# A change to a kernel

A Trainium2 kernel in Tile. Each change is traced through the code before it is run; then its result is given, and at the end why.

## The inputs

From the reference program:

~~~python
D_MODEL = 1024
BATCH = 1
SEQ = 512
DEPTH = 1
DEC_BATCH = 8
DEC_SEQ = 4
PAST_LEN = 4096
PAGE_SIZE = 128
PLE_DIM = 256
D_FF = 2816
EPS = 1e-6
SSD_HEADS = 16
SSD_HEADDIM = 64
SSD_DINNER = SSD_HEADS * SSD_HEADDIM
SSD_STATE = 128
SSD_GROUPS = 2
CONV_W = 4
SSD_CHUNK = 128
CONV_DIM = SSD_DINNER + 2 * SSD_GROUPS * SSD_STATE
HG_HEADS = 8
HG_DK = 128
HG_DV = 128
HG_WIDTH = HG_HEADS * HG_DV
HG_CHUNK = 16
D_MIX = SSD_DINNER + HG_WIDTH
D_IN_PROJ = SSD_DINNER + CONV_DIM + SSD_HEADS + 2 * HG_HEADS * HG_DK + 2 * HG_WIDTH
kernel_name = "hymba_ssd_hgrn2_macaron_step"
_drawn_inputs = setup_inputs
def setup_inputs(seed: int = 0) -> dict:
    key = jax.random.key(seed)
    ks = iter(jax.random.split(key, 40))
    f32 = jnp.float32
    nrm = lambda shape, s: jax.random.normal(next(ks), shape, f32) * s
    gain = lambda shape: 1.0 + nrm(shape, 0.02)
    dt0 = jnp.exp(jax.random.uniform(next(ks), (DEPTH, SSD_HEADS), f32, np.log(1e-3), np.log(1e-1)))
    return {
        "x_prompt": nrm((BATCH, SEQ, D_MODEL), 1.0),
        "x_sample": nrm((DEC_BATCH, DEC_SEQ, D_MODEL), 1.0),
        "state_conv": nrm((DEPTH, DEC_BATCH, CONV_W - 1, CONV_DIM), 1.0),
        "state_ssm": nrm((DEPTH, DEC_BATCH, SSD_HEADS, SSD_HEADDIM, SSD_STATE), 0.1),
        "state_hgrn": nrm((DEPTH, DEC_BATCH, HG_HEADS, HG_DK, HG_DV), 0.3),
        "p_prompt": nrm((DEPTH, BATCH, SEQ, PLE_DIM), 1.0),
        "p_sample": nrm((DEPTH, DEC_BATCH, DEC_SEQ, PLE_DIM), 1.0),
        "norm_ffn1": gain((DEPTH, D_MODEL)),
        "w_ffn1_up": nrm((DEPTH, D_MODEL, 2 * D_FF), D_MODEL ** -0.5),
        "w_ffn1_down": nrm((DEPTH, D_FF, D_MODEL), D_FF ** -0.5),
        "norm_mix": gain((DEPTH, D_MODEL)),
        "w_in": nrm((DEPTH, D_MODEL, D_IN_PROJ), D_MODEL ** -0.5),
        "conv_w": nrm((DEPTH, CONV_W, CONV_DIM), CONV_W ** -0.5),
        "conv_b": nrm((DEPTH, CONV_DIM), 0.02),
        "dt_bias": dt0 + jnp.log(-jnp.expm1(-dt0)),
        "a_log": jnp.log(jax.random.uniform(next(ks), (DEPTH, SSD_HEADS), f32, 1.0, 16.0)),
        "d_skip": gain((DEPTH, SSD_HEADS)),
        "ssd_norm": gain((DEPTH, SSD_DINNER)),
        "hg_lb_logits": nrm((DEPTH + 1, HG_HEADS * HG_DK), 0.1),
        "hg_norm": gain((DEPTH, HG_WIDTH)),
        "w_out": nrm((DEPTH, D_MIX, D_MODEL), D_MIX ** -0.5),
        "norm_ffn2": gain((DEPTH, D_MODEL)),
        "w_ffn2_up": nrm((DEPTH, D_MODEL, 2 * D_FF), D_MODEL ** -0.5),
        "w_ffn2_down": nrm((DEPTH, D_FF, D_MODEL), D_FF ** -0.5),
        "norm_ple": gain((DEPTH, D_MODEL)),
        "w_ple_gate": nrm((DEPTH, D_MODEL, D_MODEL), D_MODEL ** -0.5),
        "w_ple_proj": nrm((DEPTH, PLE_DIM, D_MODEL), PLE_DIM ** -0.5),
        "ple_post_norm": gain((DEPTH, D_MODEL)),
        "norm_final": gain((D_MODEL,)),
    }
def setup_inputs(seed=0):
    import zlib
    import numpy as np
    out = dict(_drawn_inputs(seed))
    spreads = {}
    factors = {'norm_ffn1': 4.821,
     'd_skip': 38.844,
     'ssd_norm': 28.65,
     'hg_norm': 46.838,
     'norm_ffn2': 8.0,
     'norm_ple': 64.0,
     'ple_post_norm': 64.0,
     'norm_final': 7.473}
    for name, (base, spread) in spreads.items():
        noise = np.random.default_rng([zlib.crc32(name.encode()), seed]).standard_normal(out[name].shape)
        drawn = base * np.exp(spread * noise) if base else spread * noise
        out[name] = __import__('jax').numpy.asarray(drawn.astype(out[name].dtype))
    for name, factor in factors.items():
        out[name] = (out[name] * factor).astype(out[name].dtype)
    return out
~~~

## The kernel

This version passes the check below. Parts that the changes do not touch are left out, as marked.

~~~python
from contextlib import ExitStack
import numpy as np
import concourse.bass as bass
import concourse.tile as tile
from concourse import mybir
from concourse._compat import with_exitstack
F32 = mybir.dt.float32
F32R = mybir.dt.float32r
AF = mybir.ActivationFunctionType
ALU = mybir.AluOpType
PSUM = bass.MemoryType.PSUM
DRAM = bass.MemoryType.DRAM
P = 128
T = 544
TP = 512
TS_ = 32
HN = 272
NB = 8
KD = 8
NFF = 22
NH = 8
EPS = 1e-6
VEC = {}
# ... lines 24 to 29 left out
NVEC = _o
CST = {}
# ... lines 32 to 36 left out
NCST = _o
@with_exitstack
def body(ctx, tc, xT, pT, hconv, hssm, hhg, vecs, csts, scanm, w1u, w1d, w_in, w_dt, w_o, w2u, w2d, w_pg, w_pp,
         y_o, conv_o, ssmp_o, hgp_o, ssms_o, hgs_o):
    nc = tc.nc
    V, A, G, PE = nc.vector, nc.scalar, nc.gpsimd, nc.tensor
    def tt(out, a, b, op, eng=None):
        (eng or V).tensor_tensor(out=out, in0=a, in1=b, op=op)
    def stt(out, a, s, b, op0, op1):
        V.scalar_tensor_tensor(out=out, in0=a, scalar=s, in1=b, op0=op0, op1=op1)
    def ts(out, a, s1, op0, s2=None, op1=None, eng=None):
        if s2 is None:
            (eng or V).tensor_scalar(out=out, in0=a, scalar1=s1, scalar2=None, op0=op0)
        else:
            (eng or V).tensor_scalar(out=out, in0=a, scalar1=s1, scalar2=s2, op0=op0, op1=op1)
    def act(out, in_, f, scale=1.0, bias=0.0):
        A.activation(out=out, in_=in_, func=f, scale=scale, bias=bias)
    def f32(t):
        return t.bitcast(F32)
    const = ctx.enter_context(tc.tile_pool(name="const", bufs=1))
    xwp = ctx.enter_context(tc.tile_pool(name="xwp", bufs=1))
    wp = ctx.enter_context(tc.tile_pool(name="wp", bufs=3))
    dram = ctx.enter_context(tc.tile_pool(name="dram", bufs=1, space=DRAM))
    cst = const.tile([P, NCST], F32, name="cst")
    vec = const.tile([P, NVEC], F32, name="vec")
    ones = const.tile([P, P], F32, name="ones")
    epsc = const.tile([P, 1], F32, name="epsc")
    nc.sync.dma_start(vec, vecs)
    G.memset(ones, 1.0)
    G.memset(epsc, EPS)
    def vc(name, i):
        o = VEC[name][0] + i
        return vec[:, o:o + 1]
    def vs(name, a=0, b=None):
        o, w = VEC[name]
        return vec[:, o + a:o + (w if b is None else b)]
    def cs(name):
        o, w = CST[name]
        return cst[:, o:o + w]
    big = ctx.enter_context(tc.tile_pool(name="big", bufs=2, space=PSUM))
    sm = ctx.enter_context(tc.tile_pool(name="sm", bufs=4, space=PSUM))
    def small():
        return sm.tile([P, 512], F32, name="ps_s", tag="s")
    def slab(src, n=KD):
        raw = wp.tile([P, 8, P], F32, name="wraw", tag="wraw")
        hi = wp.tile([P, 8, P], F32R, name="whi", tag="whi")
        lo = wp.tile([P, 8, P], F32R, name="wlo", tag="wlo")
        nc.sync.dma_start(raw[:, :n], src)
        A.copy(hi[:, :n], raw[:, :n])
        tt(lo[:, :n], raw[:, :n], f32(hi[:, :n]), ALU.subtract)
        return hi, lo
    def mm6(ps, whi, wlo, xhi, xlo, start, stop, m=P):
        seq = ((whi, xhi), (whi, xlo), (wlo, xhi))
        for n, (w, x) in enumerate(seq):
            for hf in range(2):
                PE.matmul(ps[:m, hf, :HN], w, x[:, hf * HN:(hf + 1) * HN], start=start and n == 0,
                          stop=stop and n == 2)
    def h2(t):
        return t.rearrange("p (a b) -> p a b", a=2)
    def new_xw(tag):
        return xwp.tile([P, T], F32R, name=tag, tag="xw", bufs=16)
    def split(src, scale):
        hi = new_xw("xwh")
        lo = new_xw("xwl")
        act(hi, src, AF.Copy, scale=scale)
        stt(lo, src, scale, f32(hi), ALU.mult, ALU.subtract)
        return hi, lo
    def inv_rms(out, srcs, n):
        for hf in range(2):
            sl = slice(hf * HN, (hf + 1) * HN)
            ps = small()
            for i, src in enumerate(srcs):
                PE.matmul(ps[:, :HN], ones, src[:, sl], start=i == 0, stop=i == len(srcs) - 1)
            act(out[:, sl], ps[:, :HN], AF.Sqrt, scale=1.0 / n, bias=epsc)
        V.reciprocal(out, out)
    def rms_prep(xs, nname, sqp):
        xw = []
        acc = None
        for k in range(KD):
            xw.append(split(xs[k], vc(nname, k)))
            sq = sqp.tile([P, T], F32, name="sq", tag="sq" if k else "sqa", bufs=2 if k else 1)
            act(sq, xs[k], AF.Square)
            if acc is None:
                acc = sq
            else:
                tt(acc, acc, sq, ALU.add, eng=G if k < 6 else V)
        return xw, acc
    def rms_r(acc):
        r = xwp.tile([P, T], F32, name="r", tag="r", bufs=2)
        inv_rms(r, [acc], 1024)
        return r
    def ffn(xs, nname, wu, wd, fp):
# ... lines 129 to 131 left out
        for j in range(NFF):
            pss = []
            for q in range(2):
                hi, lo = slab(wu[2 * j + q])
                ps = big.tile([P, 2, 512], F32, name="ps_up", tag="big")
# ... lines 137 to 140 left out
                t = fp.tile([P, T], F32, name="ft", tag="ft", bufs=4)
# ... lines 142 to 146 left out
            hh = fp.tile([P, T], F32R, name="hh", tag="h", bufs=44)
            hl = fp.tile([P, T], F32R, name="hl", tag="h", bufs=44)
# ... lines 149 to 151 left out
        for m in range(KD):
            ps = big.tile([P, 2, 512], F32, name="ps_dn", tag="big")
# ... lines 154 to 160 left out
    x_sp = dram.tile([KD, P, T], F32, name="x_sp")
    acs_d = dram.tile([5, 16, P], F32, name="acs_d")
    with tc.tile_pool(name="f1", bufs=1, reuse_waits="tile") as fp:
        xs = []
        for k in range(KD):
            t = fp.tile([P, T], F32, name=f"x{k}")
            nc.scalar.dma_start(t, xT[k])
            xs.append(t)
        nc.sync.dma_start(cst, csts)
        ffn(xs, "n_f1", w1u, w1d, fp)
        for k in range(KD):
            nc.scalar.dma_start(x_sp[k], xs[k])
        xw, acc = rms_prep(xs, "n_mix", fp)
        r = rms_r(acc)
    with tc.tile_pool(name="ma", bufs=28, reuse_waits="tile") as ap:
        def ring(nm, dt=F32):
            return ap.tile([P, T], dt, name=nm, tag="a")
        def proj(src):
            hi, lo = slab(src)
            ps = big.tile([P, 2, 512], F32, name="ps_in", tag="big")
            for k in range(KD):
                mm6(ps, hi[:, k], lo[:, k], xw[k][0], xw[k][1], k == 0, k == KD - 1)
            return ps
        cT = [ring(f"cT{m}") for m in range(12)]
        zs = [ring(f"zs{m}") for m in range(8)]
        with tc.tile_pool(name="ssd", bufs=1, reuse_waits="tile") as sp:
            hist = sp.tile([P, 12, 24], F32, name="hist")
            nc.scalar.dma_start(hist, hconv)
            ncv = sp.tile([P, 12, 27], F32, name="ncv")
            SO = 3 + TP
            for m in range(12):
                ps = proj(w_in[m])
                cin = sp.tile([P, SO + 7 * NB], F32, name="cin", bufs=2)
# ... lines 194 to 202 left out
                L = SO + 7 * NB - 3
                ca = sp.tile([P, SO + 7 * NB], F32, name="ca", bufs=2)
# ... lines 205 to 211 left out
            draw = sp.tile([P, KD, 16], F32, name="draw")
            dhi = sp.tile([P, KD, 16], F32R, name="dhi")
            dlo = sp.tile([P, KD, 16], F32R, name="dlo")
# ... lines 215 to 217 left out
            ps = big.tile([P, 2, 512], F32, name="ps_dt", tag="big")
            for k in range(KD):
                mm6(ps, dhi[:, k], dlo[:, k], xw[k][0], xw[k][1], k == 0, k == KD - 1, m=16)
            dtf = sp.tile([16, T], F32, name="dtf")
# ... lines 222 to 226 left out
            dx = sp.tile([P, 80], F32, name="dx")
            G.memset(dx[:, 64:80], 0.0)
            tt(dx[:, :64], pt[:, :64], vs("dtb", 0, 64), ALU.add)
            tt(dx[:TS_, 64:80], pt[:TS_, 64:80], vs("dtb", 64, 80)[:TS_], ALU.add)
            d1 = sp.tile([P, 80], F32, name="d1")
            d2 = sp.tile([P, 80], F32, name="d2")
            dq = sp.tile([P, 80], F32, name="dq")
            dt_ = sp.tile([P, 80], F32, name="dt_")
            stt(d1, dx, -1.0, dx, ALU.mult, ALU.min)
            act(d1, d1, AF.Exp)
            ts(d2, d1, 2.0, ALU.add)
            V.reciprocal(d2, d2)
            tt(d1, d1, d2, ALU.mult)
            tt(d2, d1, d1, ALU.mult)
            ts(dq, d2, 1.0 / 19, ALU.mult)
            for n in range(17, 1, -2):
                stt(dq, dq, 1.0 / n, d2, ALU.add, ALU.mult)
            stt(dq, dq, 1.0, d1, ALU.add, ALU.mult)
            ts(dq, dq, 2.0, ALU.mult)
            stt(dt_, dx, 0.0, dq, ALU.max, ALU.add)
            av = sp.tile([P, 80], F32, name="av")
            act(av, vs("alog"), AF.Exp)
            da = sp.tile([P, 80], F32, name="da")
            stt(da, av, -1.0, dt_, ALU.mult, ALU.mult)
            pa = small()
            PE.matmul(pa[:, 0:64], cs("triu"), da[:, 0:64], start=True, stop=True)
            PE.matmul(pa[:TS_, 64:80], cs("btri")[:TS_], da[:TS_, 64:80], start=True, stop=True)
            PE.matmul(pa[:, 80:144], cs("stril"), da[:, 0:64], start=True, stop=True)
            PE.matmul(pa[:TS_, 144:160], cs("bstril")[:TS_], da[:TS_, 64:80], start=True, stop=True)
            PE.matmul(pa[:, 160:224], ones, da[:, 0:64], start=True, stop=True)
            dam = sp.tile([TS_, NB, 16], F32, name="dam")
            tt(dam, da[:TS_, 64:80].unsqueeze(1).to_broadcast([TS_, NB, 16]),
               cs("bmask")[:TS_].unsqueeze(2).to_broadcast([TS_, NB, 16]), ALU.mult)
            PE.matmul(pa[:, 224:352], ones[:TS_], dam.rearrange("p a b -> p (a b)"), start=True, stop=True)
            acs = sp.tile([P, 80], F32, name="acs")
            V.tensor_copy(acs[:, :64], pa[:, :64])
            V.tensor_copy(acs[:TS_, 64:80], pa[:TS_, 64:80])
            din = sp.tile([P, 80], F32, name="din")
            act(din[:, :64], pa[:, :64], AF.Exp)
            act(din[:TS_, 64:80], pa[:TS_, 64:80], AF.Exp)
            dend = sp.tile([P, 80], F32, name="dend")
            act(dend[:, :64], pa[:, 80:144], AF.Exp)
            act(dend[:TS_, 64:80], pa[:TS_, 144:160], AF.Exp)
            cdk = sp.tile([P, 192], F32, name="cdk")
            act(cdk, pa[:, 160:352], AF.Exp)
            pr = small()
            prs = small()
            for c in range(4):
                PE.matmul(pr[:16, c * P:(c + 1) * P], da[:, 16 * c:16 * c + 16], cs("triu"), start=True, stop=True)
            PE.matmul(prs[:16, :TS_], da[:TS_, 64:80], cs("btri")[:TS_], start=True, stop=True)
            acr = sp.tile([16, T], F32, name="acr")
            V.tensor_copy(acr[:, :TP], pr[:16])
            V.tensor_copy(acr[:, TP:], prs[:16, :TS_])
            nc.sync.dma_start(acs_d[0:4].rearrange("c h t -> h c t"), acr[:, :TP].rearrange("p (c t) -> p c t", t=P))
            nc.sync.dma_start(acs_d[4][:, :TS_], acr[:, TP:])
            St = [None, None]
            def bc3(t, o, n, w, rows=P):
                return t[:rows, o:o + n].unsqueeze(2).to_broadcast([rows, n, w])
            def ssd_chunk(c, g):
                smpl = c == 4
                n = TS_ if smpl else P
                tsl = slice(c * P, c * P + n)
                co = 16 * c + 8 * g
                Bt = cT[8 + g]
                Ct = cT[10 + g]
                tri = cs("btri")[:TS_] if smpl else cs("triu")
                E = sp.tile([P, 8, P], F32, name="E", bufs=2)
                src = acs_d[c, 8 * g:8 * g + 8, :n]
                nc.sync.dma_start(E[:n, :, :n], src.partition_broadcast(n))
                for h in range(8):
                    ts(E[:n, h, :n], E[:n, h, :n], acs[:n, co + h:co + h + 1], ALU.subtract, 0.0, ALU.min)
                act(E[:n, :, :n], E[:n, :, :n], AF.Exp)
                pc = small()
                PE.matmul(pc[:n, :n], Bt[:, tsl], Ct[:, tsl], start=True, stop=True)
                cb = sp.tile([P, P], F32, name="cb", bufs=2)
                tt(cb[:n, :n], pc[:n, :n], tri, ALU.mult)
                tt(E[:n, :, :n], E[:n, :, :n], cb[:n, :n].unsqueeze(1).to_broadcast([n, 8, n]), ALU.mult)
                px = small()
                for q in range(4):
                    PE.transpose(px[:n, q * P:(q + 1) * P], cT[4 * g + q][:, tsl], cs("ident"))
                xdt = sp.tile([P, 8, 64], F32, name="xdt", bufs=2)
                xde = sp.tile([P, 8, 64], F32, name="xde", bufs=2)
                tt(xdt[:n], px[:n].rearrange("p (h q) -> p h q", q=64), bc3(dt_, co, 8, 64, n), ALU.mult)
                tt(xde[:n], xdt[:n], bc3(dend, co, 8, 64, n), ALU.mult)
                pb = small()
                PE.transpose(pb[:n, :P], Bt[:, tsl], cs("ident"))
                Bk = sp.tile([P, P], F32, name="Bk", bufs=2)
                A.copy(Bk[:n], pb[:n, :P])
                yk = sp.tile([P, 8, 64], F32, name="yk", bufs=2)
                pi = None
                if smpl:
                    Cm = sp.tile([P, NB, TS_], F32, name="Cm", bufs=2)
                    tt(Cm, Ct[:, tsl].unsqueeze(1).to_broadcast([P, NB, TS_]),
                       cs("bcol").rearrange("p (a b) -> p a b", b=TS_), ALU.mult)
                    Bm = sp.tile([TS_, NB, P], F32, name="Bm", tag="E", bufs=2)
                    tt(Bm, Bk[:n].unsqueeze(1).to_broadcast([n, NB, P]),
                       cs("bmask")[:n].unsqueeze(2).to_broadcast([n, NB, P]), ALU.mult)
                    pi = small()
                    for b in range(NB):
                        h0 = sp.tile([P, 512], F32, name="h0", bufs=2)
                        nc.sync.dma_start(h0, hssm[g, b])
                        PE.matmul(pi[:n], Cm[:, b], h0, start=b == 0, stop=b == NB - 1)
                        pu = small()
                        PE.matmul(pu, Bm[:, b], xde[:n].rearrange("p h q -> p (h q)"), start=True, stop=True)
                        hn = sp.tile([P, 8, 64], F32, name="hn", bufs=2)
                        tt(hn, h0.rearrange("p (h q) -> p h q", q=64), bc3(cdk, 64 + 16 * b + 8 * g, 8, 64), ALU.mult)
                        tt(hn, hn, pu.rearrange("p (h q) -> p h q", q=64), ALU.add)
                        nc.sync.dma_start(ssms_o[g, b], hn.rearrange("p h q -> p (h q)"))
                else:
                    pst = small()
                    PE.matmul(pst, Bk, xde.rearrange("p h q -> p (h q)"), start=True, stop=True)
                    So = St[g]
                    if So is not None:
                        pi = small()
                        PE.matmul(pi, Ct[:, tsl], So.rearrange("p h q -> p (h q)"), start=True, stop=True)
                    Sn = sp.tile([P, 8, 64], F32, name=f"S{g}", bufs=2)
                    p3 = pst.rearrange("p (h q) -> p h q", q=64)
                    if So is None:
                        V.tensor_copy(Sn, p3)
                    else:
                        tt(Sn, So, bc3(cdk, co, 8, 64), ALU.mult)
                        tt(Sn, Sn, p3, ALU.add)
                    St[g] = Sn
                    if c == 3:
                        nc.sync.dma_start(ssmp_o[g], Sn.rearrange("p h q -> p (h q)"))
                pn = small()
                for h in range(8):
                    PE.matmul(pn[:n, 64 * h:64 * h + 64], E[:n, h, :n], xdt[:n, h], start=True, stop=True)
                pn3 = pn[:n].rearrange("p (h q) -> p h q", q=64)
                if pi is None:
                    A.copy(yk[:n], pn3)
                else:
                    tt(yk[:n], pi[:n].rearrange("p (h q) -> p h q", q=64), bc3(din, co, 8, 64, n), ALU.mult)
                    tt(yk[:n], yk[:n], pn3, ALU.add)
                py = small()
                yf = yk.rearrange("p h q -> p (h q)")
                for q in range(4):
                    PE.transpose(py[:, q * P:q * P + n], yf[:n, q * P:(q + 1) * P], cs("ident")[:n, :n])
                    stt(cT[4 * g + q][:, tsl], cT[4 * g + q][:, tsl], vc("d_skip", 4 * g + q), py[:, q * P:q * P + n],
                        ALU.mult, ALU.add)
            for c in range(5):
                for g in range(2):
                    ssd_chunk(c, g)
            for m in range(8):
                ps = proj(w_in[12 + m])
                tt(h2(zs[m]), ps[:, :, :HN], h2(r), ALU.mult)
                act(zs[m], zs[m], AF.Silu)
            for g in range(2):
                sqs = []
                for q in range(4):
                    m = 4 * g + q
                    tt(cT[m], cT[m], zs[m], ALU.mult)
                    sq = sp.tile([P, T], F32, name="ysq", tag="ysq", bufs=3)
                    act(sq, cT[m], AF.Square)
                    if q:
                        tt(sqs[0], sqs[0], sq, ALU.add, eng=G if q < 3 else V)
                    else:
                        sqs.append(sq)
                rg = sp.tile([P, T], F32, name="rg", tag="ysq", bufs=3)
                inv_rms(rg, sqs, 512)
                for q in range(4):
                    tt(cT[4 * g + q], cT[4 * g + q], rg, ALU.mult)
        o_hg = []
        with tc.tile_pool(name="hg", bufs=1, reuse_waits="tile") as hp:
            lb = hp.tile([P, 8], F32, name="lb")
            omlb = hp.tile([P, 8], F32, name="omlb")
            lt = hp.tile([P, 8], F32, name="lt")
# ... lines 394 to 397 left out
            act(lt, lt, AF.Exp)
            tt(lt, lt, lb, ALU.add)
            V.reciprocal(lt, lt)
            tt(lb, lb, lt, ALU.mult)
            ts(omlb, lb, -1.0, ALU.mult, 1.0, ALU.add)
            smask = hp.tile([P, 2, T], F32, name="smask")
            nc.scalar.dma_start(smask, scanm)
            ats = []
            for i in range(2):
                at = hp.tile([P, 4, P], F32, name=f"att{i}")
                G.memset(at, 0.0)
                ats.append(at)
            for h in range(NH):
                base = 20 + 4 * h
                def ev(i, nm):
                    ps = proj(w_in[base + i])
                    t = hp.tile([P, T], F32, name=nm, bufs=2)
                    tt(h2(t), ps[:, :, :HN], h2(r), ALU.mult)
                    return t
                f = ev(1, "f")
                act(f, f, AF.Sigmoid)
                ts(f, f, omlb[:, h:h + 1], ALU.mult, lb[:, h:h + 1], ALU.add)
                lf = hp.tile([P, T], F32, name="lf", bufs=2)
                act(lf, f, AF.Ln)
                ts(f, f, -1.0, ALU.mult, 1.0, ALU.add)
                cw = hp.tile([P, T], F32, name="cw", bufs=2)
                bb = hp.tile([P, T], F32, name="bb", bufs=2)
                V.tensor_tensor_scan(cw, smask[:, 0], lf, 0.0, op0=ALU.mult, op1=ALU.add)
                V.tensor_tensor_scan(bb, smask[:, 1], lf, 0.0, op0=ALU.mult, op1=ALU.add)
                mid = hp.tile([P, 16], F32, name="mid", bufs=2)
                V.tensor_copy(mid, cw[:, 15:TP:32])
                bm = hp.tile([P, 4, 4], F32, name="bm", bufs=2)
                V.tensor_copy(bm.rearrange("p a b -> p (a b)"), bb[:, 15:TP:32])
                ends = hp.tile([P, 12], F32, name="ends", bufs=2)
# ... lines 432 to 437 left out
                e1 = hp.tile([P, T], F32, name="e1", bufs=1)
# ... lines 439 to 442 left out
                e2 = hp.tile([P, T], F32, name="e2", bufs=1)
                act(e2[:, :TP], bb[:, :TP], AF.Exp)
                tt(e2[:, :TP], e2[:, :TP], q[:, :TP], ALU.mult)
                dcs = hp.tile([P, 12], F32, name="dcs", bufs=2)
# ... lines 447 to 453 left out
                pw = hp.tile([P, 4, 9], F32, name="pw", bufs=2)
# ... lines 455 to 461 left out
                for i in range(1, 4):
                    kp = hp.tile([P, 4, (i + 1) * 32], F32, name=f"kp{i}", bufs=1)
# ... lines 464 to 480 left out
                vk = hp.tile([P, 4, P], F32, name="vk", bufs=1)
                kk = hp.tile([P, 4, P], F32, name="kk", bufs=1)
# ... lines 483 to 493 left out
                vks = hp.tile([TS_, 2, P], F32, name="vks", bufs=2)
                A.copy(vks.rearrange("p a b -> p (a b)"), pvs[:TS_, :2 * P])
                o = hp.tile([P, T], F32, name="o", bufs=1)
                po = small()
                S = None
                for c in range(4):
                    PE.matmul(po[:, c * P:(c + 1) * P], vk[:, c], at[:, c], start=True, stop=c == 0)
                    if c:
                        PE.matmul(po[:, c * P:(c + 1) * P], S, e2[:, c * P:(c + 1) * P], start=False, stop=True)
                    psS = small()
                    PE.matmul(psS[:, :P], kk[:, c], vk[:, c], start=True, stop=True)
                    Sn = hp.tile([P, P], F32, name="S", bufs=2)
# ... lines 506 to 509 left out
                    S = Sn
                nc.sync.dma_start(hgp_o[h], S)
                A.copy(o[:, :TP], po)
                s0 = hp.tile([P, NB, P], F32, name="s0", bufs=1)
# ... lines 514 to 516 left out
                ass = hp.tile([TS_, TS_], F32, name="ass", bufs=2)
# ... lines 518 to 524 left out
                vb = hp.tile([TS_, NB, P], F32, name="vb", bufs=1)
# ... lines 526 to 537 left out
                sq = hp.tile([P, T], F32, name="osq", tag="lf", bufs=2)
                act(sq, o, AF.Square)
                ro = hp.tile([P, T], F32, name="ro", tag="lf", bufs=2)
                inv_rms(ro, [sq], P)
                oh = ring(f"oh{h}")
                stt(oh, o, vc("hg_norm", h), og, ALU.mult, ALU.mult)
                tt(oh, oh, ro, ALU.mult)
                o_hg.append(oh)
        mo = []
        for k in range(8):
            mo.append(split(cT[k], vc("ssd_norm", k)))
        for k in range(8):
            hi = ring("ohh", F32R)
            lo = ring("ohl", F32R)
            A.copy(hi, o_hg[k])
            tt(lo, o_hg[k], f32(hi), ALU.subtract)
            mo.append((hi, lo))
        with tc.tile_pool(name="mx", bufs=1, reuse_waits="tile") as xp:
            for m in range(KD):
                xt = xp.tile([P, T], F32, name="xre", bufs=3)
                nc.scalar.dma_start(xt, x_sp[m])
                ps = big.tile([P, 2, 512], F32, name="ps_wo", tag="big")
                for s in range(2):
                    hi, lo = slab(w_o[m, :, 8 * s:8 * s + 8])
                    for k in range(8):
                        kk_ = 8 * s + k
                        mm6(ps, hi[:, k], lo[:, k], mo[kk_][0], mo[kk_][1], kk_ == 0, kk_ == 15)
                tt(h2(xt), ps[:, :, :HN], h2(xt), ALU.add)
                nc.scalar.dma_start(x_sp[m], xt)
    with tc.tile_pool(name="f2", bufs=1, reuse_waits="tile") as fp:
        xs = []
        for k in range(KD):
            t = fp.tile([P, T], F32, name=f"xb{k}")
# ... lines 571 to 575 left out
        for k in range(2):
            t = fp.tile([P, T], F32, name="pt", tag="ft", bufs=4)
            nc.scalar.dma_start(t, pT[k])
            hi = fp.tile([P, T], F32R, name="pth", tag="h", bufs=44)
            lo = fp.tile([P, T], F32R, name="ptl", tag="h", bufs=44)
# ... lines 581 to 585 left out
        for q in range(2):
            hi, lo = slab(w_pp[q])
            for mm in range(4):
                ps = big.tile([P, 2, 512], F32, name="ps_e", tag="big")
                for k in range(2):
                    mm6(ps, hi[:, 2 * mm + k], lo[:, 2 * mm + k], ph[k][0], ph[k][1], k == 0, k == 1)
                e = fp.tile([P, T], F32, name="e", tag="h", bufs=44)
                V.tensor_copy(h2(e), ps[:, :, :HN])
                es.append(e)
                sq = fp.tile([P, T], F32, name="esq", tag="h", bufs=44)
# ... lines 596 to 600 left out
        re = fp.tile([P, T], F32, name="re", tag="h", bufs=44)
# ... lines 602 to 604 left out
        for m in range(KD):
            hi, lo = slab(w_pg[m])
            ps = big.tile([P, 2, 512], F32, name="ps_pg", tag="big")
# ... lines 608 to 610 left out
            t = fp.tile([P, T], F32, name="gt", tag="ft", bufs=4)
# ... lines 612 to 615 left out
            sq = fp.tile([P, T], F32, name="sq", tag="sq" if m else "sqa", bufs=2 if m else 1)
# ... lines 617 to 622 left out
        for m in range(KD):
            yo = fp.tile([P, T], F32, name="yo", tag="ft", bufs=4)
            stt(yo, xs[m], vc("n_fin", m), rf, ALU.mult, ALU.mult)
            nc.sync.dma_start(y_o[m], yo)
_INS = ["xT", "pT", "hconv", "hssm", "hhg", "vecs", "csts", "scanm", "w1u", "w1d", "w_in", "w_dt", "w_o", "w2u",
        "w2d", "w_pg", "w_pp"]
_OUTS = [("y", (KD, P, T)), ("conv", (P, 12, 27)), ("ssmp", (2, P, 512)), ("hgp", (NH, P, P)),
         ("ssms", (2, NB, P, 512)), ("hgs", (NH, P, NB, P))]
def _shape_constants():
    s = np.arange(P)
    out = np.zeros((P, NCST), np.float32)
    def put(name, a):
        o, w = CST[name]
        out[:a.shape[0], o:o + w] = a
    put("ident", np.eye(P))
    put("triu", s[:, None] <= s[None, :])
    put("stril", s[:, None] > s[None, :])
    q = np.arange(TS_)
    same = (q[:, None] // 4) == (q[None, :] // 4)
    put("btri", same & (q[:, None] <= q[None, :]))
    put("bstril", same & (q[:, None] > q[None, :]))
    put("bmask", (q[:, None] // 4) == np.arange(NB)[None, :])
    put("bcol", np.broadcast_to(((q[None, :] // 4) == np.arange(NB)[:, None]).reshape(1, 256), (P, 256)))
    sc = np.ones((P, 2, T), np.float32)
    sc[:, 0, 0:TP:32] = 0
    sc[:, 1, 0:TP:P] = 0
    sc[:, :, TP::4] = 0
    return out, sc
def _tiles(w, order=None):
    k, m = w.shape
    return w.reshape(k // P, P, m // P, P).transpose(2, 1, 0, 3)
def _layout(i):
    a = {n: np.asarray(v) for n, v in i.items()}
# ... lines 656 to 662 left out
    rep = lambda v: np.broadcast_to(np.tile(np.asarray(v).reshape(16), 5)[None], (P, 80))
    parts = {"n_f1": col(a["norm_ffn1"]), "n_mix": col(a["norm_mix"]),
# ... lines 665 to 668 left out
             "dtb": rep(a["dt_bias"]), "alog": rep(a["a_log"])}
    d["vecs"] = np.concatenate([parts[n] for n in VEC], 1)
    d["csts"], d["scanm"] = _shape_constants()
    def up(w):
        t = _tiles(w)
        return np.stack([t[:NFF], t[NFF:]], 1).reshape(2 * NFF, P, KD, P)
    d["w1u"], d["w2u"] = up(a["w_ffn1_up"][0]), up(a["w_ffn2_up"][0])
    d["w1d"], d["w2d"] = _tiles(a["w_ffn1_down"][0]), _tiles(a["w_ffn2_down"][0])
    w = a["w_in"][0]
    z, xbc, dtw, q, f, v, og = np.split(w, [1024, 2560, 2576, 3600, 4624, 5648], axis=1)
    hd = np.stack([_tiles(t) for t in (q, f, v, og)], 1).reshape(32, P, KD, P)
    d["w_in"] = np.concatenate([_tiles(xbc), _tiles(z), hd], 0)
    d["w_dt"] = dtw.reshape(KD, P, 16).transpose(1, 0, 2)
    d["w_o"] = _tiles(a["w_out"][0])
    d["w_pg"] = _tiles(a["w_ple_gate"][0])
# ... lines 684 to 686 left out
def kernel(**inputs):
# ... lines 688 to 693 left out
    for name in _INS:
        arr = np.ascontiguousarray(lay[name])
        arrays[f"in_{name}"] = arr
        args.append(nc.dram_tensor(f"in_{name}", arr.shape, mybir.dt.from_np(arr.dtype), kind="ExternalInput").ap())
    for name, shape in _OUTS:
        args.append(nc.dram_tensor(f"out_{name}", shape, F32, kind="ExternalOutput").ap())
# ... lines 700 to 704 left out
    cv = g["conv"].transpose(1, 0, 2).reshape(1536, 27)
# ... lines 706 to 714 left out
~~~

## The check

Each version is built for the chip and then run in the instruction-level simulator with its race detector on. The run must end, and the outputs must be finite and agree with the reference within bounds. A version can fail by a data race, a semaphore race, a deadlock, NaN or inf, wrong values, a read of memory that it has not written, or a refusal by the build. The simulator fills memory that was never written with NaN and refuses most reads of bytes that still belong to an earlier tile. Tile gives a tile its slot at its first write; tiles of one tag take their slots in the order in which the code first writes them, while other ready work may be reordered; a deadlock over slots is found when the kernel is built.

## Change 1, to the kernel above

~~~diff
--- before.py
+++ after.py
@@ -6,6 +6,7 @@
 from concourse._compat import with_exitstack
 F32 = mybir.dt.float32
 F32R = mybir.dt.float32r
+BF16 = mybir.dt.bfloat16
 AF = mybir.ActivationFunctionType
 ALU = mybir.AluOpType
 PSUM = bass.MemoryType.PSUM
@@ -28,6 +29,7 @@
     VEC[_n] = (_o, _w)
     _o += _w
 NVEC = _o
+UNITS = [[(0, 0), (0, 1)], [(1, 0), (1, 1)], [(2, 0)], [(2, 1)], [(3, 0)], [(3, 1)], [(4, 0)], [(4, 1)]]
 CST = {}
 _o = 0
 for _n, _w in (("ident", 128), ("triu", 128), ("stril", 128), ("btri", 32), ("bstril", 32), ("bmask", 8),
@@ -36,7 +38,7 @@
     _o += _w
 NCST = _o
 @with_exitstack
-def body(ctx, tc, xT, pT, hconv, hssm, hhg, vecs, csts, scanm, w1u, w1d, w_in, w_dt, w_o, w2u, w2d, w_pg, w_pp,
+def body(ctx, tc, xT, pT, hconv, hssm, hhg, vecs, csts, w1u, w1d, w_in, w_dt, w_o, w2u, w2d, w_pg, w_pp,
          y_o, conv_o, ssmp_o, hgp_o, ssms_o, hgs_o):
     nc = tc.nc
     V, A, G, PE = nc.vector, nc.scalar, nc.gpsimd, nc.tensor
@@ -172,7 +174,7 @@
             nc.scalar.dma_start(x_sp[k], xs[k])
         xw, acc = rms_prep(xs, "n_mix", fp)
         r = rms_r(acc)
-    with tc.tile_pool(name="ma", bufs=28, reuse_waits="tile") as ap:
+    with tc.tile_pool(name="ma", bufs=20, reuse_waits="tile") as ap:
         def ring(nm, dt=F32):
             return ap.tile([P, T], dt, name=nm, tag="a")
         def proj(src):
@@ -182,8 +184,10 @@
                 mm6(ps, hi[:, k], lo[:, k], xw[k][0], xw[k][1], k == 0, k == KD - 1)
             return ps
         cT = [ring(f"cT{m}") for m in range(12)]
-        zs = [ring(f"zs{m}") for m in range(8)]
-        with tc.tile_pool(name="ssd", bufs=1, reuse_waits="tile") as sp:
+        with ExitStack() as mix:
+            dp = mix.enter_context(tc.tile_pool(name="dtp", bufs=1, reuse_waits="tile"))
+            cvs = ExitStack()
+            sp = cvs.enter_context(tc.tile_pool(name="cv", bufs=1, reuse_waits="tile"))
             hist = sp.tile([P, 12, 24], F32, name="hist")
             nc.scalar.dma_start(hist, hconv)
             ncv = sp.tile([P, 12, 27], F32, name="ncv")
@@ -231,7 +235,7 @@
             d1 = sp.tile([P, 80], F32, name="d1")
             d2 = sp.tile([P, 80], F32, name="d2")
             dq = sp.tile([P, 80], F32, name="dq")
-            dt_ = sp.tile([P, 80], F32, name="dt_")
+            dt_ = dp.tile([P, 80], F32, name="dt_")
             stt(d1, dx, -1.0, dx, ALU.mult, ALU.min)
             act(d1, d1, AF.Exp)
             ts(d2, d1, 2.0, ALU.add)
@@ -246,7 +250,7 @@
             stt(dt_, dx, 0.0, dq, ALU.max, ALU.add)
             av = sp.tile([P, 80], F32, name="av")
             act(av, vs("alog"), AF.Exp)
-            da = sp.tile([P, 80], F32, name="da")
+            da = dp.tile([P, 80], F32, name="da")
             stt(da, av, -1.0, dt_, ALU.mult, ALU.mult)
             pa = small()
             PE.matmul(pa[:, 0:64], cs("triu"), da[:, 0:64], start=True, stop=True)
@@ -258,16 +262,16 @@
             tt(dam, da[:TS_, 64:80].unsqueeze(1).to_broadcast([TS_, NB, 16]),
                cs("bmask")[:TS_].unsqueeze(2).to_broadcast([TS_, NB, 16]), ALU.mult)
             PE.matmul(pa[:, 224:352], ones[:TS_], dam.rearrange("p a b -> p (a b)"), start=True, stop=True)
-            acs = sp.tile([P, 80], F32, name="acs")
+            acs = dp.tile([P, 80], F32, name="acs")
             V.tensor_copy(acs[:, :64], pa[:, :64])
             V.tensor_copy(acs[:TS_, 64:80], pa[:TS_, 64:80])
-            din = sp.tile([P, 80], F32, name="din")
+            din = dp.tile([P, 80], F32, name="din")
             act(din[:, :64], pa[:, :64], AF.Exp)
             act(din[:TS_, 64:80], pa[:TS_, 64:80], AF.Exp)
-            dend = sp.tile([P, 80], F32, name="dend")
+            dend = dp.tile([P, 80], F32, name="dend")
             act(dend[:, :64], pa[:, 80:144], AF.Exp)
             act(dend[:TS_, 64:80], pa[:TS_, 144:160], AF.Exp)
-            cdk = sp.tile([P, 192], F32, name="cdk")
+            cdk = dp.tile([P, 192], F32, name="cdk")
             act(cdk, pa[:, 160:352], AF.Exp)
             pr = small()
             prs = small()
@@ -279,7 +283,10 @@
             V.tensor_copy(acr[:, TP:], prs[:16, :TS_])
             nc.sync.dma_start(acs_d[0:4].rearrange("c h t -> h c t"), acr[:, :TP].rearrange("p (c t) -> p c t", t=P))
             nc.sync.dma_start(acs_d[4][:, :TS_], acr[:, TP:])
-            St = [None, None]
+            cvs.close()
+            sp = mix.enter_context(tc.tile_pool(name="ssd", bufs=1, reuse_waits="tile"))
+            hp = mix.enter_context(tc.tile_pool(name="hg", bufs=1, reuse_waits="tile"))
+            St = [sp.tile([P, 8, 64], F32, name=f"S{g}") for g in range(2)]
             def bc3(t, o, n, w, rows=P):
                 return t[:rows, o:o + n].unsqueeze(2).to_broadcast([rows, n, w])
             def ssd_chunk(c, g):
@@ -290,7 +297,7 @@
                 Bt = cT[8 + g]
                 Ct = cT[10 + g]
                 tri = cs("btri")[:TS_] if smpl else cs("triu")
-                E = sp.tile([P, 8, P], F32, name="E", bufs=2)
+                E = sp.tile([P, 8, P], F32, name="E", bufs=1)
                 src = acs_d[c, 8 * g:8 * g + 8, :n]
                 nc.sync.dma_start(E[:n, :, :n], src.partition_broadcast(n))
                 for h in range(8):
@@ -298,57 +305,54 @@
                 act(E[:n, :, :n], E[:n, :, :n], AF.Exp)
                 pc = small()
                 PE.matmul(pc[:n, :n], Bt[:, tsl], Ct[:, tsl], start=True, stop=True)
-                cb = sp.tile([P, P], F32, name="cb", bufs=2)
+                cb = sp.tile([P, P], F32, name="cb", bufs=1)
                 tt(cb[:n, :n], pc[:n, :n], tri, ALU.mult)
                 tt(E[:n, :, :n], E[:n, :, :n], cb[:n, :n].unsqueeze(1).to_broadcast([n, 8, n]), ALU.mult)
                 px = small()
                 for q in range(4):
                     PE.transpose(px[:n, q * P:(q + 1) * P], cT[4 * g + q][:, tsl], cs("ident"))
-                xdt = sp.tile([P, 8, 64], F32, name="xdt", bufs=2)
-                xde = sp.tile([P, 8, 64], F32, name="xde", bufs=2)
+                xdt = sp.tile([P, 8, 64], F32, name="xdt", bufs=1)
+                xde = sp.tile([P, 8, 64], F32, name="xde", bufs=1)
                 tt(xdt[:n], px[:n].rearrange("p (h q) -> p h q", q=64), bc3(dt_, co, 8, 64, n), ALU.mult)
                 tt(xde[:n], xdt[:n], bc3(dend, co, 8, 64, n), ALU.mult)
                 pb = small()
                 PE.transpose(pb[:n, :P], Bt[:, tsl], cs("ident"))
-                Bk = sp.tile([P, P], F32, name="Bk", bufs=2)
+                Bk = sp.tile([P, P], F32, name="Bk", bufs=1)
                 A.copy(Bk[:n], pb[:n, :P])
-                yk = sp.tile([P, 8, 64], F32, name="yk", bufs=2)
+                yk = sp.tile([P, 8, 64], F32, name="yk", bufs=1)
                 pi = None
                 if smpl:
-                    Cm = sp.tile([P, NB, TS_], F32, name="Cm", bufs=2)
+                    Cm = sp.tile([P, NB, TS_], F32, name="Cm", bufs=1)
                     tt(Cm, Ct[:, tsl].unsqueeze(1).to_broadcast([P, NB, TS_]),
                        cs("bcol").rearrange("p (a b) -> p a b", b=TS_), ALU.mult)
-                    Bm = sp.tile([TS_, NB, P], F32, name="Bm", tag="E", bufs=2)
+                    Bm = sp.tile([TS_, NB, P], F32, name="Bm", tag="E", bufs=1)
                     tt(Bm, Bk[:n].unsqueeze(1).to_broadcast([n, NB, P]),
                        cs("bmask")[:n].unsqueeze(2).to_broadcast([n, NB, P]), ALU.mult)
                     pi = small()
                     for b in range(NB):
-                        h0 = sp.tile([P, 512], F32, name="h0", bufs=2)
+                        h0 = sp.tile([P, 512], F32, name="h0", bufs=3)
                         nc.sync.dma_start(h0, hssm[g, b])
                         PE.matmul(pi[:n], Cm[:, b], h0, start=b == 0, stop=b == NB - 1)
                         pu = small()
                         PE.matmul(pu, Bm[:, b], xde[:n].rearrange("p h q -> p (h q)"), start=True, stop=True)
-                        hn = sp.tile([P, 8, 64], F32, name="hn", bufs=2)
-                        tt(hn, h0.rearrange("p (h q) -> p h q", q=64), bc3(cdk, 64 + 16 * b + 8 * g, 8, 64), ALU.mult)
-                        tt(hn, hn, pu.rearrange("p (h q) -> p h q", q=64), ALU.add)
-                        nc.sync.dma_start(ssms_o[g, b], hn.rearrange("p h q -> p (h q)"))
+                        h3 = h0.rearrange("p (h q) -> p h q", q=64)
+                        tt(h3, h3, bc3(cdk, 64 + 16 * b + 8 * g, 8, 64), ALU.mult)
+                        tt(h0, h0, pu, ALU.add)
+                        nc.sync.dma_start(ssms_o[g, b], h0)
                 else:
                     pst = small()
                     PE.matmul(pst, Bk, xde.rearrange("p h q -> p (h q)"), start=True, stop=True)
-                    So = St[g]
-                    if So is not None:
+                    S_ = St[g]
+                    p3 = pst.rearrange("p (h q) -> p h q", q=64)
+                    if c == 0:
+                        V.tensor_copy(S_, p3)
+                    else:
                         pi = small()
-                        PE.matmul(pi, Ct[:, tsl], So.rearrange("p h q -> p (h q)"), start=True, stop=True)
-                    Sn = sp.tile([P, 8, 64], F32, name=f"S{g}", bufs=2)
-                    p3 = pst.rearrange("p (h q) -> p h q", q=64)
-                    if So is None:
-                        V.tensor_copy(Sn, p3)
-                    else:
-                        tt(Sn, So, bc3(cdk, co, 8, 64), ALU.mult)
-                        tt(Sn, Sn, p3, ALU.add)
-                    St[g] = Sn
+                        PE.matmul(pi, Ct[:, tsl], S_.rearrange("p h q -> p (h q)"), start=True, stop=True)
+                        tt(S_, S_, bc3(cdk, co, 8, 64), ALU.mult)
+                        tt(S_, S_, p3, ALU.add)
                     if c == 3:
-                        nc.sync.dma_start(ssmp_o[g], Sn.rearrange("p h q -> p (h q)"))
+                        nc.sync.dma_start(ssmp_o[g], S_.rearrange("p h q -> p (h q)"))
                 pn = small()
                 for h in range(8):
                     PE.matmul(pn[:n, 64 * h:64 * h + 64], E[:n, h, :n], xdt[:n, h], start=True, stop=True)
@@ -364,30 +368,7 @@
                     PE.transpose(py[:, q * P:q * P + n], yf[:n, q * P:(q + 1) * P], cs("ident")[:n, :n])
                     stt(cT[4 * g + q][:, tsl], cT[4 * g + q][:, tsl], vc("d_skip", 4 * g + q), py[:, q * P:q * P + n],
                         ALU.mult, ALU.add)
-            for c in range(5):
-                for g in range(2):
-                    ssd_chunk(c, g)
-            for m in range(8):
-                ps = proj(w_in[12 + m])
-                tt(h2(zs[m]), ps[:, :, :HN], h2(r), ALU.mult)
-                act(zs[m], zs[m], AF.Silu)
-            for g in range(2):
-                sqs = []
-                for q in range(4):
-                    m = 4 * g + q
-                    tt(cT[m], cT[m], zs[m], ALU.mult)
-                    sq = sp.tile([P, T], F32, name="ysq", tag="ysq", bufs=3)
-                    act(sq, cT[m], AF.Square)
-                    if q:
-                        tt(sqs[0], sqs[0], sq, ALU.add, eng=G if q < 3 else V)
-                    else:
-                        sqs.append(sq)
-                rg = sp.tile([P, T], F32, name="rg", tag="ysq", bufs=3)
-                inv_rms(rg, sqs, 512)
-                for q in range(4):
-                    tt(cT[4 * g + q], cT[4 * g + q], rg, ALU.mult)
-        o_hg = []
-        with tc.tile_pool(name="hg", bufs=1, reuse_waits="tile") as hp:
+            o_hg = []
             lb = hp.tile([P, 8], F32, name="lb")
             omlb = hp.tile([P, 8], F32, name="omlb")
             lt = hp.tile([P, 8], F32, name="lt")
@@ -400,8 +381,11 @@
             V.reciprocal(lt, lt)
             tt(lb, lb, lt, ALU.mult)
             ts(omlb, lb, -1.0, ALU.mult, 1.0, ALU.add)
-            smask = hp.tile([P, 2, T], F32, name="smask")
-            nc.scalar.dma_start(smask, scanm)
+            smask = hp.tile([P, 2, T], BF16, name="smask")
+            G.memset(smask, 1.0)
+            G.memset(smask[:, 0, 0:TP:32], 0.0)
+            G.memset(smask[:, 1, 0:TP:P], 0.0)
+            G.memset(smask[:, :, TP::4], 0.0)
             ats = []
             for i in range(2):
                 at = hp.tile([P, 4, P], F32, name=f"att{i}")
@@ -543,22 +527,43 @@
                 stt(oh, o, vc("hg_norm", h), og, ALU.mult, ALU.mult)
                 tt(oh, oh, ro, ALU.mult)
                 o_hg.append(oh)
-        mo = []
-        for k in range(8):
-            mo.append(split(cT[k], vc("ssd_norm", k)))
-        for k in range(8):
-            hi = ring("ohh", F32R)
-            lo = ring("ohl", F32R)
-            A.copy(hi, o_hg[k])
-            tt(lo, o_hg[k], f32(hi), ALU.subtract)
-            mo.append((hi, lo))
+                for c, g in UNITS[h]:
+                    ssd_chunk(c, g)
         with tc.tile_pool(name="mx", bufs=1, reuse_waits="tile") as xp:
+            mo = []
+            for k in range(8):
+                hi = xp.tile([P, T], F32R, name="ohh", tag="ohl", bufs=16)
+                lo = xp.tile([P, T], F32R, name="ohl", tag="ohl", bufs=16)
+                A.copy(hi, o_hg[k])
+                tt(lo, o_hg[k], f32(hi), ALU.subtract)
+                mo.append((hi, lo))
+            for g in range(2):
+                sqs = []
+                for q in range(4):
+                    m = 4 * g + q
+                    ps = proj(w_in[12 + m])
+                    z = xp.tile([P, T], F32, name="z", bufs=2)
+                    tt(h2(z), ps[:, :, :HN], h2(r), ALU.mult)
+                    act(z, z, AF.Silu)
+                    tt(cT[m], cT[m], z, ALU.mult)
+                    sq = xp.tile([P, T], F32, name="ysq", tag="ysq", bufs=3)
+                    act(sq, cT[m], AF.Square)
+                    if q:
+                        tt(sqs[0], sqs[0], sq, ALU.add, eng=G if q < 3 else V)
+                    else:
+                        sqs.append(sq)
+                rg = xp.tile([P, T], F32, name="rg", bufs=2)
+                inv_rms(rg, sqs, 512)
+                for q in range(4):
+                    m = 4 * g + q
+                    tt(cT[m], cT[m], rg, ALU.mult)
+                    mo.append(split(cT[m], vc("ssd_norm", m)))
             for m in range(KD):
                 xt = xp.tile([P, T], F32, name="xre", bufs=3)
                 nc.scalar.dma_start(xt, x_sp[m])
                 ps = big.tile([P, 2, 512], F32, name="ps_wo", tag="big")
                 for s in range(2):
-                    hi, lo = slab(w_o[m, :, 8 * s:8 * s + 8])
+                    hi, lo = slab(w_o[m, :, 8 - 8 * s:16 - 8 * s])
                     for k in range(8):
                         kk_ = 8 * s + k
                         mm6(ps, hi[:, k], lo[:, k], mo[kk_][0], mo[kk_][1], kk_ == 0, kk_ == 15)
@@ -624,7 +629,7 @@
             yo = fp.tile([P, T], F32, name="yo", tag="ft", bufs=4)
             stt(yo, xs[m], vc("n_fin", m), rf, ALU.mult, ALU.mult)
             nc.sync.dma_start(y_o[m], yo)
-_INS = ["xT", "pT", "hconv", "hssm", "hhg", "vecs", "csts", "scanm", "w1u", "w1d", "w_in", "w_dt", "w_o", "w2u",
+_INS = ["xT", "pT", "hconv", "hssm", "hhg", "vecs", "csts", "w1u", "w1d", "w_in", "w_dt", "w_o", "w2u",
         "w2d", "w_pg", "w_pp"]
 _OUTS = [("y", (KD, P, T)), ("conv", (P, 12, 27)), ("ssmp", (2, P, 512)), ("hgp", (NH, P, P)),
          ("ssms", (2, NB, P, 512)), ("hgs", (NH, P, NB, P))]
@@ -643,11 +648,7 @@
     put("bstril", same & (q[:, None] > q[None, :]))
     put("bmask", (q[:, None] // 4) == np.arange(NB)[None, :])
     put("bcol", np.broadcast_to(((q[None, :] // 4) == np.arange(NB)[:, None]).reshape(1, 256), (P, 256)))
-    sc = np.ones((P, 2, T), np.float32)
-    sc[:, 0, 0:TP:32] = 0
-    sc[:, 1, 0:TP:P] = 0
-    sc[:, :, TP::4] = 0
-    return out, sc
+    return out
 def _tiles(w, order=None):
     k, m = w.shape
     return w.reshape(k // P, P, m // P, P).transpose(2, 1, 0, 3)
@@ -668,7 +669,7 @@
              "n_ple": col(a["norm_ple"]), "ple_post": col(a["ple_post_norm"]), "n_fin": col(a["norm_final"]),
              "dtb": rep(a["dt_bias"]), "alog": rep(a["a_log"])}
     d["vecs"] = np.concatenate([parts[n] for n in VEC], 1)
-    d["csts"], d["scanm"] = _shape_constants()
+    d["csts"] = _shape_constants()
     def up(w):
         t = _tiles(w)
         return np.stack([t[:NFF], t[NFF:]], 1).reshape(2 * NFF, P, KD, P)
~~~

### Trace

1. The diff, hunk by hunk.
- `BF16` and `UNITS` are new names. `scanm` leaves the signature, `_INS`, `_shape_constants` and `_layout`.
- Pool `ma` goes from 28 to 20 slots and the `zs` rings go.
- The `ssd` pool becomes three: `dtp` (dt_, da, acs, din, dend, cdk), `cv` (closed after the `acs_d` stores) and `ssd`. `hg` now opens beside `ssd`.
- `St` becomes two in-place tiles.
- In `ssd_chunk`, E, cb, xdt, xde, Bk, yk, Cm and Bm (tag "E") go to `bufs=1`. h0 gets 3 slots and absorbs hn.
- `smask` is bf16 and built by memsets.
- Chunks are called from the head loop through `UNITS`.
- The z projections, group norm and splits move into `mx`; `mo` holds HGRN first, and the `w_o` slice is swapped.

2. Do the units cover all chunks in order? `UNITS` has 8 entries for `NH = 8`. Heads 0 and 1 run chunks 0 and 1 for both groups. Heads 2 and 3 run (2,0) and (2,1), heads 4 and 5 run (3,0) and (3,1), heads 6 and 7 run (4,0) and (4,1). Each group sees c = 0, 1, 2, 3, 4, so `if c == 0: V.tensor_copy(S_, p3)` writes the state before the c = 1 matmul reads it. All ten pairs occur once.

3. Does the swapped `w_o` slice match `mo`? At s=0 the slice is 8:16, and `mo[0..7]` are the o_hg pairs, whose w_out rows are 1024 onward, tiles 8 to 15. At s=1 the slice is 0:8, and `mo[8..15]` are the cT splits. The line `w_o[m, :, 8 - 8 * s:16 - 8 * s]` agrees.

4. Ring count in `ma`: 12 cT plus 8 oh gives 20 slots, and the old ohh/ohl rings have moved to `xp` with 16 slots for 16 tiles. Nothing printed asks for a 21st.

5. Is `smask` right? `G.memset(smask, 1.0)` fills 2 x 544. The three strided memsets reproduce the removed host lines: 0:512:32 in row 0, 0:512:128 in row 1, 512::4 in both. Values 0 and 1 are exact in bf16, and the scan reads them beside fp32 `lf`; the Vector engine computes in fp32 internally. The first write precedes every read.

6. Is the in-place h0 ordered? `PE.matmul(pi[:n], Cm[:, b], h0, ...)` reads h0, then `tt(h3, h3, ...)` overwrites it. Tile tracks that write-after-read on the same tile, and the store follows `tt(h0, h0, pu, ALU.add)`. h0 has three slots for eight trips per group, each released by its store. The same tracking orders `S_`: the pi matmul reads the old state before the scaling overwrites it.

7. Is there room for three pools together? Bytes per partition, from printed tiles:
- const: cst 712 x 4 = 2848, ones 512, epsc 32, and vec, whose width is not printed, about 1250. About 4640.
- xwp 18 x 2176 = 39168; wp 9 x 4096 = 36864; ma 20 x 2176 = 43520.
- dtp 5 x 320 + 768 = 2368.
- ssd: S0 and S1 4096, E 4096, cb 512, xdt 2048, xde 2048, Bk 512, yk 2048, Cm 1024, h0 6144: 22528.
- hg: lb, omlb, lt 96; smask 2176; att 4096; lf, cw, bb 13056; small tiles 832; e1, e2 4352; kp 4608; vk, kk 4096; vks 2048; o 2176; S 1024; s0 4096; ass 256; vb 4096: 47008. The `ev` tiles add 4352 per tag; with four tags, 17408.

The sum is about 213,500 against 208 KiB = 212,992, a limit the Trainium skill's SBUF page gives only approximately. The number of `ev` tags and the vec width sit in left-out lines. The total cannot be fixed, so space remains a real doubt, not a finding.

8. Does splitting group 0 in `mx` before group 1's projections lock the xw slots? xwp's tag "xw" has 16 slots, all held by `xw[0..7]`. At g=0 `split(cT[m], ...)` writes the 17th tile, so it needs `xw` released, and the last readers are the `proj(w_in[12 + m])` matmuls for m = 4 to 7, later in the code. Those projections need wp slabs, "big" banks, z (2 slots), and cT[4..7]. None of these depends on a split, and ready work may be reordered ahead of a blocked first write. After m = 7 the slots free. The z, ysq and rg slots also free without any split, so no cycle is forced here.

9. Does tag "E" with one slot work in the sample chunk? For c = 4 the code writes:
- `E = sp.tile([P, 8, P], F32, name="E", bufs=1)`, first written by the DMA of `acs_d`.
- `Bm = sp.tile([TS_, NB, P], F32, name="Bm", tag="E", bufs=1)`, first written by `tt(Bm, Bk[:n]...)`.
- After the b loop, `PE.matmul(pn[:n, 64 * h:64 * h + 64], E[:n, h, :n], xdt[:n, h], ...)` reads E eight times.

Bm therefore takes E's only slot and can be first written only after the h = 7 pn matmul. Formerly two slots let E and Bm live together. Could the pn matmuls simply be moved ahead, since they need only E and xdt?

10. Follow the PSUM tag. `small()` gives every tile `tag="s"`, with 4 banks. In chunk (4,0) the order in the code is pc, px, pb, pi, pu(b=0), ..., pu(b=7), pn, py. Tiles of one tag are first written in code order, so pn's first write must follow pu(0) through pu(7). pu(0)'s first write is `PE.matmul(pu, Bm[:, b], xde...)`, which reads Bm. The chain closes:
- pu(0) waits for Bm's write;
- Bm waits for E's release;
- E's release waits for the pn matmuls;
- pn waits its turn in tag "s" behind pu(0).

Reordering cannot break it, because the "s" order is fixed, and free banks do not help. Chunks 0 to 3 have no Bm: each E is released by pn before the next chunk's E, so they go through. Chunk (4,0), at h = 6, is the first that cannot.

11. Remaining places. `cvs.close()` comes after the last printed uses of acr, dam, av and dx; the tiles still needed (dt_, acs, din, dend, cdk) are in `dtp`. `sp` is rebound before `ssd_chunk` is called, so the closure sees the new pool. `_layout` and `kernel` are partly left out; the printed `_INS` loop and signature agree on the missing `scanm`.

12. Weighing. The E/Bm cycle holds on every schedule, and it is found when the slots are assigned at build. The space total is close to the limit but depends on left-out lines, so a refusal for lack of room is the second possibility. The forecast is a deadlock at the sample chunk of group 0.

Verdict before the run: it deadlocks (chance of passing: 4 in 100).

### Result

The version was refused by the build.

~~~text
ValueError: Not enough space for pool "hg" with 62.90625 kb per partition, max_allocated=0 in MemoryType.SB. There was 62.25 kb per partition left
  Pool allocated at kernel.py:288
  line 702, in kernel: body(tc, *args)
~~~

## Trying a fix

The message says that pool "hg" wants 62.90625 kb (64,416 bytes) per partition and finds 62.25 kb (63,744) left: 672 bytes short. Step 7's hg sum, 47,008 plus 17,408 for likely four `ev` tags, is exactly 64,416. The change opens "hg" beside "ssd", whose 22,528 bytes include `h0` at `bufs=3`, 6,144. A repair must supply 672 bytes; returning `h0` to two slots frees 2,048 and keeps the overlap and the in-place update. Allocation stops before scheduling, so the cycle of steps 9 and 10 is hidden: `Bm` needs the only "E" slot, while `pn` waits behind `pu` in tag "s". A second "E" slot would cost 4,096 bytes, so the `pn` matmuls must instead precede `Bm` and `pu` in the code.

~~~diff
--- before.py
+++ after.py
@@ -320,4 +320,7 @@
                 Bk = sp.tile([P, P], F32, name="Bk", bufs=1)
                 A.copy(Bk[:n], pb[:n, :P])
+                pn = small()
+                for h in range(8):
+                    PE.matmul(pn[:n, 64 * h:64 * h + 64], E[:n, h, :n], xdt[:n, h], start=True, stop=True)
                 yk = sp.tile([P, 8, 64], F32, name="yk", bufs=1)
                 pi = None
@@ -331,5 +334,5 @@
                     pi = small()
                     for b in range(NB):
-                        h0 = sp.tile([P, 512], F32, name="h0", bufs=3)
+                        h0 = sp.tile([P, 512], F32, name="h0", bufs=2)
                         nc.sync.dma_start(h0, hssm[g, b])
                         PE.matmul(pi[:n], Cm[:, b], h0, start=b == 0, stop=b == NB - 1)
@@ -354,7 +357,4 @@
                     if c == 3:
                         nc.sync.dma_start(ssmp_o[g], S_.rearrange("p h q -> p (h q)"))
-                pn = small()
-                for h in range(8):
-                    PE.matmul(pn[:n, 64 * h:64 * h + 64], E[:n, h, :n], xdt[:n, h], start=True, stop=True)
                 pn3 = pn[:n].rearrange("p (h q) -> p h q", q=64)
                 if pi is None:
~~~

Pool "hg" should find 64.25 kb for its 62.90625 kb. In the sample chunk `pn` is written before `pi`, so E is released before `Bm` takes its slot. Then `pn` and `pi` hold two of the four "s" banks and the `pu` tiles alternate through the other two. No other single-slot tag shows a cycle. The remaining risk is a hidden fault in the late splits, the bf16 scan operand or left-out lines. Chance of passing: 83 in 100.

The patched version passed the check.

The run confirms that the two edits together pass, in the simulator and not on a chip. The `h0` edit supplies the missing room; moving `pn` frees no bytes in SBUF. Neither edit was tested alone. The overlap is kept with fewer slots: `h0` has two, not three, and `pn`, held beside `pi`, leaves `pu` two "s" banks instead of three. "must instead precede" is too strong as well: room could be freed for a second slot. The count of four `ev` tags rests partly on left-out lines; the size in the message agrees with it.

## Why change 1 failed

The rule comes from the message: a pool's per-partition size must fit what the pools already open have left. Before the change `ssd` had closed when `hg` opened, so the two never needed room together. Taking `ma` from 28 to 20 slots, shrinking `smask` to bf16 and cutting most `ssd` tiles to one slot did not make up for that.

On a chip. The build refuses this version, so no program exists and nothing reaches a chip.

The trace in hindsight. Step 7 went wrong in its conclusion, "space remains a real doubt, not a finding". Its `hg` figure was exact, and its total, 213,504, was already 512 bytes above the 212,992 it quoted. It assumed that unseen lines might bring the total down. But `q` and `og` are read in printed lines, `ev(1, "f")` is printed, and `hd` stacks `(q, f, v, og)`, so four names were the natural count; further hidden tiles could only add. On its own figures, only the estimated `vec` width could still lower the sum. With that estimate, the held pools plus the 63,744 bytes left come to slightly less than 208 KiB, not more.

Step 12 then ranked the deadlock first. The allocation of `hg` failed, so no result tests the E/Bm cycle of steps 9 and 10. By the stated slot rules that argument holds, but no run had the space mended with the cycle still in place. The patched version does not have the cycle, and its pass agrees with the argument without proving it.

To carry over. When a change makes pools that were open in turn open together, add every slot in bytes; if the printed tiles alone already exceed the limit, forecast a refusal, since unseen tiles can only add.
